# A change to a kernel

A Trainium2 kernel in Tile. Each change is traced through the code before it is run; then its result is given, and at the end why.

## The inputs

From the reference program:

~~~python
D_MODEL = 1024
BATCH = 1
SEQ = 512
DEPTH = 2
HEAD_DIM = 64
ROT_DIM = HEAD_DIM // 4
ROPE_THETA = 500000.0
A_HEADS = (D_MODEL // 2) // (2 * HEAD_DIM)
B_HEADS = (D_MODEL // 2) // HEAD_DIM
KV_LORA = D_MODEL // 4
IDX_HEADS = 4
IDX_DIM = 64
TOPK_MAX = 256
QBLOCK = 128
C_WIDTH = D_MODEL // 2
CONV_W = 3
POOL_WINDOWS = (2, 4, 8, 16)
POOL_WIDTH = D_MODEL // 2
POOL_GROUP = POOL_WIDTH // len(POOL_WINDOWS)
MEM_LEN = 256
X_HEADS = 4
X_HEAD_DIM = D_MODEL // 8
D_FF = 4 * D_MODEL
EPS = 1e-6
N_EVEN = (DEPTH + 1) // 2
N_ODD = DEPTH // 2
EVEN_SPLITS = (A_HEADS * 2 * HEAD_DIM, A_HEADS * 2 * HEAD_DIM, A_HEADS * 2 * HEAD_DIM,
               B_HEADS * HEAD_DIM, KV_LORA, IDX_HEADS * IDX_DIM, IDX_DIM, IDX_HEADS)
EVEN_IN = sum(EVEN_SPLITS)
ODD_SPLITS = (C_WIDTH, C_WIDTH, C_WIDTH, POOL_WIDTH)
ODD_IN = sum(ODD_SPLITS)
DEPTH_2 = 1
MIX_WIDTH = D_MODEL
MLSTM_WIDTH = MIX_WIDTH // 2
ATTN_WIDTH = MIX_WIDTH - MLSTM_WIDTH
MLSTM_HEADS = 4
MLSTM_QKV_BLOCK = 4
def setup_inputs(seed=0):
    out = dict(first_inputs(seed))
    for name, value in second_inputs(seed + 1).items():
        if name != "x":
            out[name + "_2"] = value
    return out
def setup_inputs(seed=0):
    import zlib
    import numpy as np
    out = dict(_drawn_inputs(seed))
    spreads = {}
    factors = {'g_xattn': 8.0,
     'g_mem': 5.953,
     'gq_x': 8.0,
     'gk_x': 8.0,
     'g_kv_b': 5.274,
     'gq_b': 8.0,
     'gk_b': 7.635,
     'g_kidx': 3.253,
     'pool_scale': 3.425,
     'b_ada_2': 6.75,
     'norm1_g_2': 8.0,
     'conv_b_2': 8.0,
     'b_igate_2': 171.256,
     'b_fgate_2': 3.873,
     'mlstm_norm_g_2': 64.0,
     'mlstm_skip_2': 8.0,
     'q_norm_g_2': 8.0,
     'k_norm_g_2': 8.0,
     'rel_bias_2': 8.0,
     'norm2_g_2': 8.0,
     'b_router_2': 22.88}
    for name, (base, spread) in spreads.items():
        noise = np.random.default_rng([zlib.crc32(name.encode()), seed]).standard_normal(out[name].shape)
        drawn = base * np.exp(spread * noise) if base else spread * noise
        out[name] = jnp.asarray(drawn.astype(out[name].dtype))
    for name, factor in factors.items():
        out[name] = (out[name] * factor).astype(out[name].dtype)
    return out
~~~

## The kernel

This version passes the check below. Parts that the changes do not touch are left out, as marked.

~~~python
# ... lines 1 to 4 stand in the diff
import concourse.tile as tile
from concourse import mybir
from concourse._compat import with_exitstack
F32 = mybir.dt.float32
F32R = mybir.dt.float32r
BF16 = mybir.dt.bfloat16
I32 = mybir.dt.int32
AF = mybir.ActivationFunctionType
OP = mybir.AluOpType
AX = mybir.AxisListType
PSUM = bass.MemoryType.PSUM
DRAM = bass.MemoryType.DRAM
D = 1024
S = 512
KT = D // 128
TT = S // 128
# ... lines 21 to 23 left out
STAGES = ("mix0", "xa0", "mlp0", "mix1", "xa1", "mlp1", "mix2", "moe")
# ... lines 25 to 33 left out
    o, d = 0, {}
    for nm, n in table:
        d[nm] = (o, n)
        o += n
    return d, o
COL, NCOL = offsets(COLS)
ROW, NROW = offsets(ROWS)
class Net:
    def __init__(self, ctx, tc, a, out, stages=STAGES, tap=None):
        self.ctx, self.tc, self.nc = ctx, tc, tc.nc
        self.a, self.out = a, out
        self.stages = stages
        self.tap = tap or (lambda name, t: None)
        self.flip = 0
        self.lo_pool, self.wflip = True, 0
# ... lines 49 to 54 stand in the diff
        self.now += 1
        while True:
            for j, (t, fn) in enumerate(self.due):
                if t <= self.now:
                    del self.due[j]
                    fn()
                    break
            else:
                return
    def drain(self):
        while self.due:
            self.tick()
    def weave(self, main, *others):
        for _ in main:
            for g in others:
                next(g, None)
            self.tick()
    def evac(self, dst, src, scale=None):
        nc = self.nc
        self.flip ^= 1
        if self.flip:
            if scale is None:
                nc.vector.tensor_copy(dst, src)
            else:
                nc.vector.tensor_scalar(dst, src, scale, None, op0=OP.mult)
        else:
            nc.scalar.activation(dst, src, AF.Copy, scale=1.0 if scale is None else scale)
    def split(self, hi, lo, src, scale=None, eng=None):
        nc = self.nc
        eng = eng or nc.vector
        nc.scalar.activation(hi, src, AF.Copy, scale=1.0 if scale is None else scale)
        h = hi.bitcast(F32)
        if scale is None:
            eng.tensor_tensor(lo, src, h, op=OP.subtract)
        else:
            eng.scalar_tensor_tensor(lo, src, scale, h, op0=OP.mult, op1=OP.subtract)
    def mm3(self, ps, lh, ll, rh, rl, start, stop):
        mm = self.nc.tensor.matmul
        mm(ps, lh, rh, start=start, stop=False)
        mm(ps, lh, rl, start=False, stop=False)
        mm(ps, ll, rh, start=False, stop=stop)
    def bank(self, shape, name):
        return self.ps.tile(shape, F32, tag="mm", name=name, bufs=6)
    def small(self, shape, tag, bufs=None):
        return self.sm.tile(shape, F32, tag=tag, name=tag, bufs=bufs)
    def wload(self, ap, kt, c):
# ... lines 101 to 103 left out
        for w in ap:
            n = w.shape[1]
# ... lines 106 to 110 left out
        self.split(hi, lo, raw, eng=nc.gpsimd if self.lo_pool and self.wflip else nc.vector)
        return hi, lo
    def log_exp(self):
        self.tc.keep_in_program_order(self.nc.scalar.add_instruction(mybir.InstLoadActFuncSet(
            name=self.nc.get_next_instruction_name(), act_func_set_id=6, engine=mybir.EngineType.Activation,
            ins=[], outs=[])))
    def rsqrt(self, v, n, scale=None):
        nc = self.nc
        p = v.shape[0]
# ... lines 120 to 129 left out
    def proj_tok(self, xh, xl, w, n, done, tiles=TT, kt=KT, group=TT):
        half = max(1, CH // n)
        w = w if isinstance(w, list) else [w]
        ws = [self.wload([v[k * 128:min(k + half, kt) * 128] for v in w], min(half, kt - k), n)
              for k in range(0, kt, half)]
        for g in range(0, tiles, group):
            ps = {i: self.bank([128, n], "mm_tok") for i in range(g, min(g + group, tiles))}
            for c, (wh, wl) in enumerate(ws):
                for i, p in ps.items():
                    o = slice(i * 128, (i + 1) * 128)
                    for j in range(min(half, kt - c * half)):
                        k = c * half + j
                        self.mm3(p, xh[:, k, o], xl[:, k, o], wh[:, j], wl[:, j], k == 0, k == kt - 1)
                    if c == len(ws) - 1:
                        done(i, p)
                yield
    def proj_feat(self, xh, xl, w, m, kt=KT, n=S):
        per = max(1, CH // (kt * 128))
        for c in range(0, m, per):
            g = min(per, m - c)
            wh, wl = self.wload([w[:, c * 128:(c + g) * 128]], kt, g * 128)
            for j in range(g):
                ps = self.bank([128, n], "mm_feat")
                s = slice(j * 128, (j + 1) * 128)
                for k in range(kt):
                    self.mm3(ps, wh[:, k, s], wl[:, k, s], xh[:, k], xl[:, k], k == 0, k == kt - 1)
                yield c + j, ps
    def transposes(self, blocks, p=128):
        pt = self.ps.tile([128, 4, 128], F32, tag="tp", name="tp")
        for j, b in enumerate(blocks):
            self.nc.tensor.transpose(pt[:, j, :p], b, self.ident[:p, :p])
        return pt
    def bcast_rows(self, cols, n=TT):
        nc = self.nc
        dg = self.wk.tile([128, n, 128], F32, tag="ss", name="diag", bufs=1)
        for t in range(n):
            nc.vector.tensor_scalar(dg[:, t], self.ident, cols[:, t:t + 1], None, op0=OP.mult)
        pb = self.bank([128, n * 128], "mm_bc")
        for t in range(n):
# ... lines 169 to 186 stand in the diff
            xh = self.xs.tile([128, KT, n], F32R, tag="xh", name="xh")
            xl = self.xs.tile([128, KT, n], F32R, tag="xl", name="xl")
        ss = self.squares(src, n, lambda k: self.split(xh[:, k], xl[:, k], src[:, k], gcol[:, k:k + 1]), even)
        rs, rb = self.rms_cols(ss, n, row)
        return xh, xl, rs, rb
    def rms_cols(self, ss, n, row):
        nc = self.nc
        nt = n // 128
        pc = self.ps.tile([128, nt], F32, tag="tp", name="tp_c")
        for t in range(nt):
            nc.tensor.matmul(pc[:, t:t + 1], ss[:, t * 128:(t + 1) * 128], self.ones[:, 0:1], start=True, stop=True)
        v = self.small([128, nt], "rs_v")
        nc.vector.tensor_scalar(v, pc, 1.0 / D, EPS, op0=OP.mult, op1=OP.add)
        r = self.rsqrt(v, nt)
        rs = self.small([128, nt], "rs_c", 2)
        nc.vector.tensor_copy(rs, r)
        rb = None
        if row:
            pb = self.bcast_rows(rs, nt)
            rb = self.wk.tile([128, n], F32, tag="rb", name="rb", bufs=1)
            nc.scalar.copy(rb, pb)
        return rs, rb
    def setup(self):
        nc, tc, ctx, a = self.nc, self.tc, self.ctx, self.a
        pool = lambda name, **k: ctx.enter_context(tc.tile_pool(name=name, **k))
# ... lines 212 to 214 left out
        self.ps = pool("ps", bufs=2, space=PSUM)
        self.xs = pool("xs", bufs=1, side="right")
        self.dense = ctx.enter_context(ExitStack())
        self.wp = self.dense.enter_context(tc.tile_pool(name="wts", bufs=3, side="right"))
        self.wk = self.dense.enter_context(tc.tile_pool(name="work", bufs=2, side="right"))
        self.kvs = ctx.enter_context(ExitStack())
        self.xT = self.res.tile([128, KT, S], F32, name="xT")
        self.par = cp.tile([128, NCOL], F32, name="par")
        nc.scalar.dma_start(self.par, a["par"])
        for k in range(0, KT, 2):
            nc.sync.dma_start(self.xT[:, k:k + 2], a["xT"][k * 128:(k + 2) * 128].rearrange("(k p) s -> p k s", p=128))
        self.ident = cp.tile([128, 128], F32, name="ident")
        nc.scalar.dma_start(self.ident, a["c_ident"])
        self.row = cp.tile([128, NROW], F32, name="row")
        nc.scalar.dma_start(self.row, a["row"].to_broadcast([128, NROW]))
        self.ones = cp.tile([128, 128], F32, name="ones")
        nc.vector.memset(self.ones, 1.0)
        self.identb = cp.tile([128, 128], BF16, name="identb")
        nc.vector.tensor_copy(self.identb, self.ident)
# ... lines 234 to 253 left out
    def add_x(self, m, ps):
        self.nc.vector.tensor_tensor(self.xT[:, m], self.xT[:, m], ps, op=OP.add)
    def rope_tables(self, pool):
# ... lines 257 to 262 left out
        nc.vector.tensor_tensor(ang[:, 0], posf[:, :, None].to_broadcast([128, TT, 8]),
                                self.r("c_inv")[:, None, :].to_broadcast([128, TT, 8]), op=OP.mult)
# ... lines 265 to 267 left out
        c1 = 6.28125
        c2 = float(np.float32(np.round((two_pi - c1) * 2 ** 22) / 2 ** 22))
        c3 = two_pi - c1 - c2
# ... lines 271 to 273 left out
        for c in (c1, c2, c3):
# ... lines 275 to 289 left out
    def rope_gain(self, pool, nm, sin, cos):
# ... lines 291 to 293 left out
        for h in range(2):
            o = slice(8 * h, 8 * h + 8)
            nc.vector.tensor_copy(c[:, :, o], cos)
            nc.vector.tensor_scalar(s[:, :, o], sin, 1.0 if h else -1.0, None, op0=OP.mult)
        if nm in ROW:
            g = self.r(nm)
            nc.vector.tensor_tensor(c, c, g[:, None, :].to_broadcast([128, TT, 16]), op=OP.mult)
            for h in range(2):
                nc.vector.tensor_tensor(s[:, :, 8 * h:8 * h + 8], s[:, :, 8 * h:8 * h + 8],
                                        g[:, None, 8 - 8 * h:16 - 8 * h].to_broadcast([128, TT, 8]), op=OP.mult)
        return c, s
    def rope(self, x, nh, c, s, i, vec=False):
# ... lines 306 to 308 left out
        for h in range(2):
            eng.tensor_tensor(t[:, :, 8 * h:8 * h + 8], x[:, :, 8 - 8 * h:16 - 8 * h],
                              s[:, i, None, 8 * h:8 * h + 8].to_broadcast([128, nh, 8]), op=OP.mult)
        eng.tensor_tensor(u, x[:, :, 0:16], c[:, i, None].to_broadcast([128, nh, 16]), op=OP.mult)
        eng.tensor_tensor(x[:, :, 0:16], t, u, op=OP.add)
    def head_norm(self, dst, ps, nh, e, rs, vec=False):
        nc = self.nc
        sq = self.wk.tile([128, nh * e], F32, tag="sq", name="sq")
        sc = 1.0 if rs is None else rs
        nc.scalar.activation(sq, ps, AF.Square, scale=sc)
        if not vec:
            nc.scalar.activation(dst.rearrange("p h e -> p (h e)"), ps, AF.Copy, scale=sc)
        ss = self.small([128, nh], "hn_s")
        nc.vector.tensor_reduce(ss, sq.rearrange("p (h e) -> p h e", h=nh), axis=AX.X, op=OP.add)
        nc.vector.tensor_scalar(ss, ss, 1.0 / e, EPS, op0=OP.mult, op1=OP.add)
        r = self.rsqrt(ss, nh, rs if vec else None)
        src = ps.rearrange("p (h e) -> p h e", h=nh) if vec else dst
        (nc.vector if vec else nc.gpsimd).tensor_tensor(dst, src, r[:, :, None].to_broadcast([128, nh, e]), op=OP.mult)
    def scores(self, qT, kT, n, mask=None, mask_at=0):
        nc = self.nc
        ps = self.bank([128, n], "at_s")
        nc.tensor.matmul(ps, qT, kT, start=True, stop=True)
        if mask is not None:
            nc.tensor.matmul(ps[:, mask_at:], self.identb, mask, start=False, stop=True, skip_group_check=True)
# ... lines 333 to 336 left out
        nc.vector.tensor_reduce(mx, ps, axis=AX.X, op=OP.max, negate=True)
        p = self.at.tile([128, n], F32, tag="p", name="p", bufs=8)
        nc.scalar.activation(p, ps, AF.Exp, bias=mx, accum_out=sums)
        return p
    def rows_T(self, p, nk):
        pt = self.transposes([p[:, k * 128:(k + 1) * 128] for k in range(nk)])
        PT = self.at.tile([128, 4, 128], F32, tag="pt", name="pt", bufs=3)
        self.evac(PT[:, 0:nk], pt[:, 0:nk])
        return PT
    def even_mixer(self):
        nc, a = self.nc, self.a
        with ExitStack() as c:
            pool = lambda name, **k: c.enter_context(self.tc.tile_pool(name=name, **k))
            self.mp = mp = pool("mix0", bufs=1)
            w = a["w_in_e"][0]
            self.log_exp()
            xh, xl, rs, _ = self.norm(self.g("g_mix", 0, 8), even=True)
            nlam = mp.tile([128, 1], F32, name="nlam")
            with self.tc.tile_pool(name="mix0t", bufs=1) as tp:
                sin, cos = self.rope_tables(tp)
                self.log_exp()
                tab = {nm: self.rope_gain(mp, nm, sin, cos)
                       for nm in ("gq_a", "gk_a", "gq_b", "gk_b", "g_kidx", "one")}
                lv = tp.tile([128, 4, 64], F32, name="lv")
                nc.scalar.dma_start(lv.rearrange("p j e -> p (j e)"), a["lam"].to_broadcast([128, 256]))
                nc.vector.tensor_tensor(lv[:, 0:2], lv[:, 0:2], lv[:, 2:4], op=OP.mult)
                ls = tp.tile([128, 2], F32, name="ls")
# ... lines 364 to 372 left out
            def ckv(i, ps):
# ... lines 374 to 376 left out
                ss = self.small([128, 2], "hn_s")
                sq = self.wk.tile([128, 320], F32, tag="sq", name="sq")
# ... lines 379 to 468 left out
            def attn_a():
                def norm_a(h, po, r0):
# ... lines 471 to 473 left out
                    sq = self.wk.tile([128, TT, 128], F32, tag="sq", name="sq")
# ... lines 475 to 553 left out
            yh = self.xs.tile([128, KT, S], F32R, tag="xh", name="yh")
            yl = self.xs.tile([128, KT, S], F32R, tag="xl", name="yl")
# ... lines 556 to 572 left out
    def mem_kv(self, l, pool, tags):
        nc, a = self.nc, self.a
        kvp = self.kvs.enter_context(self.tc.tile_pool(name=f"kv{l}", bufs=1, side="right"))
# ... lines 576 to 582 left out
        _, _, rs, _ = self.norm(self.g("g_mem", l, 8), src=memT, n=256, xh=mh, xl=ml)
# ... lines 584 to 594 left out
    def cross(self, l):
        nc, a = self.nc, self.a
        with ExitStack() as c:
# ... lines 598 to 608 left out
            xh, xl, rs, _ = self.norm(self.g("g_xattn", l, 8))
            qT = mp.tile([128, 4, S], F32, name="qxT")
            yh = mp.tile([128, 4, S], F32R, name="yxh")
            yl = mp.tile([128, 4, S], F32R, name="yxl")
# ... lines 613 to 661 left out
    def mlp(self, l):
        nc, a = self.nc, self.a
        G = 4
        with self.tc.tile_pool(name=f"mlp{l}", bufs=2) as hp, ExitStack() as c:
# ... lines 666 to 669 left out
            xh, xl, _, rb = self.norm(self.g("g_mlp", l, 8), row=True)
            for f in range(0, 32, G):
                hh = hp.tile([128, G, S], F32R, tag="hh", name="hh")
                hl = hp.tile([128, G, S], F32R, tag="hl", name="hl")
                for j, ps in self.proj_feat(xh, xl, a["w_up"][l][:, f * 128:(f + G) * 128], G):
                    t = self.wk.tile([128, S], F32, tag="sq", name="up")
                    nc.vector.tensor_tensor(t, ps, rb, op=OP.mult)
                    u = self.wk.tile([128, S], F32, tag="hd", name="up2", bufs=4)
                    nc.vector.scalar_tensor_tensor(u, t, 0.0, t, op0=OP.max, op1=OP.mult)
                    self.split(hh[:, j], hl[:, j], u)
                for m, ps in self.proj_feat(hh, hl, a["w_down"][l][f * 128:(f + G) * 128], KT, kt=G):
                    self.add_x(m, ps)
                    if m % 2:
                        next(fill, None)
            for _ in fill:
                pass
            self.lo_pool = True
    def odd_mixer(self):
        nc, a = self.nc, self.a
        with self.tc.tile_pool(name="mix1", bufs=2) as mp:
            cnt = mp.tile([128, 4, 16], F32, name="cnt", bufs=1)
            nc.sync.dma_start(cnt, a["c_cnt"][None].to_broadcast([128, 4, 16]))
            wpool = mp.tile([128, 4, 128], F32, name="wpool", bufs=1)
            nc.sync.dma_start(wpool, a["w_pool"][0].rearrange("g c d -> c g d"))
            xh, xl, _, rb = self.norm(self.g("g_mix", 1, 8), row=True)
            yh = mp.tile([128, KT, S], F32R, name="yh1", bufs=1)
            yl = mp.tile([128, KT, S], F32R, name="yl1", bufs=1)
            w = a["w_in_o"][0]
            def one(c):
                (_, ps), = self.proj_feat(xh, xl, w[:, c * 128:(c + 1) * 128], 1)
                return ps
            for g in range(4):
# ... lines 702 to 715 left out
                def pooled(g=g, p=p):
                    ps = self.bank([128, S], "mm_p")
                    nc.tensor.matmul(ps, wpool[:, g], p, start=True, stop=True)
                    self.split(yh[:, 4 + g], yl[:, 4 + g], ps, self.g("pool_scale")[:, g:g + 1])
# ... lines 720 to 722 left out
            for c in range(4):
# ... lines 724 to 737 left out
                self.split(yh[:, c], yl[:, c], g2)
            self.drain()
            for m, ps in self.proj_feat(yh, yl, a["w_out_o"][0], KT):
                self.add_x(m, ps)
    def modulation(self, mp):
# ... lines 743 to 749 left out
        for g in range(3):
            ps = self.bank([128, 512], "mm_ada")
            for k in range(KT):
                wt = mp.tile([128, 2048], F32, tag="wada", name="wada", bufs=2)
                nc.sync.dma_start(wt, a["w_ada_2"][0, k * 128:(k + 1) * 128, g * 2048:(g + 1) * 2048])
                for j in range(4):
                    nc.tensor.matmul(ps[32 * j:32 * j + 1], cT[:, k:k + 1], wt[:, j * 512:(j + 1) * 512],
                                     start=k == 0, stop=k == KT - 1, skip_group_check=True,
                                     tile_position=(0, 32 * j))
                yield
            row = mp.tile([1, 2048], F32, tag="mrow", name="mrow")
            for q in range(4):
                self.evac(row[:, q * 512:(q + 1) * 512], ps[32 * q:32 * q + 1])
            yield
            pm = self.ps.tile([128, 16], F32, tag="tp", name="tp_m")
            for j in range(16):
                nc.tensor.matmul(pm[:, j:j + 1], row[:, j * 128:(j + 1) * 128], self.ones[0:1, 0:1],
                                 start=True, stop=True, skip_group_check=True)
            o = slice(16 * g, 16 * g + 16)
            nc.vector.tensor_tensor(mod[:, o], pm, self.g("b_ada_2")[:, o], op=OP.add)
    def norm_mod(self, gcol, i):
# ... lines 771 to 774 left out
        ss = self.squares(self.xT)
        _, rb = self.rms_cols(ss, S, True)
        xh = self.xs.tile([128, KT, S], F32R, tag="xh", name="xh")
        xl = self.xs.tile([128, KT, S], F32R, tag="xl", name="xl")
        for k in range(KT):
            t = self.wk.tile([128, S], F32, tag="sq", name="nm")
            nc.scalar.activation(t, self.xT[:, k], AF.Copy, scale=gs[:, k:k + 1])
            (nc.gpsimd if k % 2 else nc.vector).tensor_tensor(t, t, rb, op=OP.mult)
            nc.scalar.activation(xh[:, k], t, AF.Identity, bias=sh[:, k:k + 1])
            nc.vector.scalar_tensor_tensor(xl[:, k], t, sh[:, k:k + 1], xh[:, k].bitcast(F32),
                                           op0=OP.add, op1=OP.subtract)
        return xh, xl
    def mixer2(self):
        nc, a, tc = self.nc, self.a, self.tc
        self.log_exp()
        if self.mod is None:
            with tc.tile_pool(name="mod", bufs=1) as p:
                for _ in self.modulation(p):
                    pass
        with ExitStack() as c:
            pool = lambda name, **k: c.enter_context(tc.tile_pool(name=name, **k))
            mp = pool("mix2", bufs=1)
            dp = pool("mix2d", bufs=1, space=DRAM)
            tbd = dp.tile([8, 1024], F32, name="tbd")
            with tc.tile_pool(name="bias", bufs=1) as bp:
# ... lines 800 to 805 left out
                for j in range(2):
                    ps = self.bank([8, 512], "mm_b")
                    nc.tensor.matmul(ps, rel, hot[:, j * 512:(j + 1) * 512], start=True, stop=True)
                    self.evac(tb[:, j * 512:(j + 1) * 512], ps)
                nc.sync.dma_start(tbd, tb)
            xh, xl = self.norm_mod(self.g("norm1_g_2"), 0)
# ... lines 812 to 815 left out
            c2 = ExitStack()
            ap = c2.enter_context(tc.tile_pool(name="mix2b", bufs=1))
            self.at = c2.enter_context(tc.tile_pool(name="mix2a", bufs=2))
# ... lines 819 to 822 left out
            def part(off, nh, first):
                def done(i, ps):
                    o = slice(i * 128, (i + 1) * 128)
                    if off:
                        pg = ps[:, 0:16].rearrange("p (d g h) -> p d g h", d=2, g=2)
                        dg = gt[:, i].rearrange("p (d g h) -> p d g h", d=2, g=2)
                        for j, nm in enumerate(("b_igate_2", "b_fgate_2")):
                            nc.vector.tensor_tensor(dg[:, :, j], pg[:, :, j],
                                                    self.r(nm).rearrange("p (d h) -> p d h", d=2), op=OP.add)
                    if nh:
                        t = self.wk.tile([128, nh, 64], F32, tag="hd", name="hd", bufs=4)
                        self.head_norm(t, ps[:, off:off + nh * 64], nh, 64, None)
                        def turn():
                            pt = self.transposes([t[:, 2 * j:2 * j + 2].rearrange("p h e -> p (h e)")
                                                  for j in range(nh // 2)])
                            for j in range(nh // 2):
                                b = first // 2 + j
                                dst, g = (qT, "q_norm_g_2") if b < 4 else (kT, "k_norm_g_2")
                                self.evac(dst[:, b % 4, o], pt[:, j], self.g(g))
                        self.later(2, turn)
                    if first == 12:
                        self.evac(v[:, i, 0:128], ps[:, 256:384])
                    if first == 16:
                        self.evac(v[:, i, 128:512], ps)
                return done
            for c0, n, off, nh, first in lay:
                self.weave(self.proj_tok(xh, xl, w[:, c0:c0 + n], n, part(off, nh, first)))
            nc.vector.memset(xm[:, :, 0:2], 0.0)
            nc.vector.memset(xm[:, :, 2 + S:], 0.0)
            for m, ps in self.proj_feat(xh, xl, w[:, 0:1024], 8):
                if m < 4:
                    self.evac(xm[:, m, 2:2 + S], ps)
                else:
                    nc.scalar.activation(og[:, m - 4], ps, AF.Sigmoid)
                self.tick()
            self.drain()
            yh = self.xs.tile([128, KT, S], F32R, tag="xh", name="yh")
            yl = self.xs.tile([128, KT, S], F32R, tag="xl", name="yl")
# ... lines 861 to 869 stand in the diff
            pool = lambda name, **k: c.enter_context(tc.tile_pool(name=name, **k))
            lp = pool("mlstm", bufs=1)
            l2 = pool("mlstm2", bufs=2)
            E = lp.tile([128, 3, 4, 4], F32, name="E")
            for j, nm in enumerate(("w_q_blk_2", "w_k_blk_2", "w_v_blk_2")):
                nc.sync.dma_start(E[:, j], a[nm][0].rearrange("(c b) i j -> (b i) c j", c=4))
            bm = lp.tile([128, 32], F32, name="bm")
            nc.sync.dma_start(bm, a["c_bd"])
            bd = lp.tile([128, 3, 4, 128], F32, name="bd")
            for j in range(3):
                for h in range(4):
                    nc.vector.tensor_tensor(bd[:, j, h].rearrange("p (b j) -> p b j", j=4),
                                            E[:, j, h, None].to_broadcast([128, 32, 4]),
                                            bm[:, :, None].to_broadcast([128, 32, 4]), op=OP.mult)
# ... lines 884 to 887 left out
            for h in range(4):
                t = self.wk.tile([128, S], F32, tag="hd", name="cv", bufs=4)
# ... lines 890 to 894 left out
            for t in range(TT):
# ... lines 896 to 899 left out
                self.evac(v[:, t, :, 0:128], ps)
# ... lines 901 to 929 left out
            pc = self.ps.tile([128, 2, 2, TT, 4], F32, tag="tp", name="tp_c")
            for d in range(2):
                nc.tensor.matmul(pc[:, 0, d].rearrange("p t h -> p (t h)"), tri[:, d],
                                 lf[:, d].rearrange("p t h -> p (t h)"), start=True, stop=True)
                nc.tensor.matmul(pc[:, 1, d].rearrange("p t h -> p (t h)"), self.ones,
# ... lines 935 to 946 left out
            for d in range(2):
                pb = self.ps.tile([4, S], F32, tag="mm", bufs=6, name="mm_rb")
                pa = self.ps.tile([4, S], F32, tag="mm", bufs=6, name="mm_ra")
                for t in range(TT):
                    o = slice(t * 128, (t + 1) * 128)
                    nc.tensor.matmul(pb[:, o], lf[:, d, t], tri[:, d], start=True, stop=True, skip_group_check=True)
                    nc.tensor.matmul(pa[:, o], ig[:, d, t], self.ident, start=True, stop=False, skip_group_check=True)
                    nc.tensor.matmul(pa[:, o], nlf[:, d, t], tri[:, d], start=False, stop=True, skip_group_check=True)
                ar = l2.tile([4, S], F32, tag="ar", name="ar")
                nc.vector.tensor_copy(ar, pa)
                for n in range(TT):
                    t = n if d == 0 else TT - 1 - n
                    o = slice(t * 128, (t + 1) * 128)
                    rev = slice(None) if d == 0 else slice(None, None, -1)
                    src = ar[:, o][:, rev]
                    dst = mr[:, d, o][:, rev]
                    nc.vector.tensor_tensor_scan(dst, src, src, un[:, d, n:n + 1], OP.max, OP.max)
                    end = (t + 1) * 128 - 1 if d == 0 else t * 128
                    nc.vector.tensor_tensor(un[:, d, n + 1:n + 2], mr[:, d, end:end + 1], pb[:, end:end + 1], op=OP.add)
            pm = self.ps.tile([128, 2, TT, 4], F32, tag="tp", name="tp_m")
            for d in range(2):
                for t in range(TT):
                    nc.tensor.matmul(pm[:, d, t], mr[:, d, t * 128:(t + 1) * 128], self.ident[0:4, 0:4],
                                     start=True, stop=True, skip_group_check=True)
# ... lines 971 to 975 left out
            nc.vector.tensor_scalar(sel, self.ident[0:4, 0:4, None].to_broadcast([4, 4, 128]), -1.0, None, op0=OP.mult)
            for h in range(4):
                nm = l2.tile([128, 2, S], F32, tag="nm", name="nmr")
                for d in range(2):
                    ps = self.ps.tile([128, S], F32, tag="mm", bufs=6, name="mm_nm")
                    nc.tensor.matmul(ps, sel[:, h], mr[:, d], start=True, stop=True)
                    self.evac(nm[:, d], ps)
                qT = l2.tile([128, S], F32, tag="qm", name="qmT")
                kT = l2.tile([128, S], F32, tag="km", name="kmT")
                for j, dst, sc in ((0, qT, None), (1, kT, 128 ** -0.5)):
                    ps = self.ps.tile([128, S], F32, tag="mm", bufs=6, name="mm_bd")
                    nc.tensor.matmul(ps, bd[:, j, h], xc[:, h], start=True, stop=True)
                    self.evac(dst, ps, sc)
# ... lines 989 to 1010 left out
                ss = self.sm.tile([128, TT], F32, tag="ml_s", name="ml_s")
                for t in range(TT):
                    po = self.ps.tile([128, 2, 129], F32, tag="mm", bufs=6, name="mm_lo")
                    for d in range(2):
                        js = range(t, TT) if d else range(t + 1)
                        for j in js:
                            blk = P[j][:, t if d else j + 1 + t - j]
                            nc.tensor.matmul(po[:, d], blk, v[:, j, h], start=j == js[0], stop=j == js[-1],
                                             skip_group_check=True)
# ... lines 1020 to 1026 left out
                    sq = l2.tile([128, 128], F32, tag="zd", name="sqh")
                    nc.scalar.activation(sq, hm[:, t], AF.Square, accum_out=ss[:, t:t + 1])
                vv = self.sm.tile([128, TT], F32, tag="ml_v", name="ml_v")
                nc.vector.tensor_scalar(vv, ss, 1.0 / 128, EPS, op0=OP.mult, op1=OP.add)
                r = self.rsqrt(vv, TT)
                nc.vector.tensor_tensor(hm, hm, r[:, :, None].to_broadcast([128, TT, 128]), op=OP.mult)
                pt = self.transposes([hm[:, t] for t in range(TT)])
                y = self.wk.tile([128, S], F32, tag="hd", name="ym", bufs=4)
# ... lines 1035 to 1038 left out
                self.split(yh[:, h], yl[:, h], y)
    def dilated(self, qT, kT, v, tbd, yh, yl):
        nc = self.nc
        d = tbd[:]
        with self.tc.tile_pool(name="dil", bufs=2) as lp:
# ... lines 1044 to 1047 left out
            for hp in range(4):
                po = [self.ps.tile([128, S], F32, tag="mm", bufs=6, name="mm_o") for m in range(2)]
                T = []
                for m in range(2):
# ... lines 1052 to 1056 left out
                    self.split(th, tl, tr)
                    T.append((th, tl))
                for i in range(TT):
                    o = slice(i * 128, (i + 1) * 128)
                    s = slice(384 - i * 128, 896 - i * 128)
                    PT = []
                    for m in range(2):
                        b = slice(64 * m, 64 * m + 64)
# ... lines 1065 to 1067 left out
                        nc.tensor.matmul(ps, idr, T[m][1][:, s], start=False, stop=True)
                        sums = self.small([128, 1], "b_s", 6)
                        p = self.exp_rows(ps, S, sums)
                        rr = self.sm.tile([128, 1], F32, tag="b_r", name="b_r")
                        nc.vector.reciprocal(rr, sums)
                        nc.vector.tensor_scalar(p, p, rr, None, op0=OP.mult)
                        PT.append(self.rows_T(p, TT))
                    for k in range(TT):
                        for m in range(2):
                            e = (2 * hp + m) * 64
                            q = slice(64 * m, 64 * m + 64)
                            nc.tensor.matmul(po[m][q, o], v[:, k, e:e + 64], PT[m][:, k],
                                             start=k == 0, stop=k == TT - 1, skip_group_check=True)
                for m in range(2):
                    q = slice(64 * m, 64 * m + 64)
# ... lines 1083 to 1098 stand in the diff
        wr = mo.tile([128, KT, E], F32, name="wr_r")
        nc.scalar.dma_start(wr, a["w_router_2"][0].rearrange("(k p) e -> p k e", p=128))
        wg = mo.tile([128, KT, E], F32, name="wr_g")
        nc.vector.tensor_tensor(wg, wr, gs[:, :, None].to_broadcast([128, KT, E]), op=OP.mult)
        nc.vector.tensor_tensor(wr, wr, sh[:, :, None].to_broadcast([128, KT, E]), op=OP.mult)
        pb = self.bank([128, KT * E], "mm_rb")
        nc.tensor.matmul(pb, self.ones, wr.rearrange("p k e -> p (k e)"), start=True, stop=True)
        bias = mo.tile([128, E], F32, name="rbias")
        nc.vector.tensor_reduce(bias, pb.rearrange("p (k e) -> p e k", k=KT), axis=AX.X, op=OP.add)
# ... lines 1108 to 1125 stand in the diff
        nc.vector.tensor_tensor(lg, lg, mx[:, :, None].to_broadcast([128, TT, E]), op=OP.subtract)
        nc.scalar.activation(lg, lg, AF.Exp)
        nc.vector.tensor_reduce(mx, lg, axis=AX.X, op=OP.add)
        nc.vector.reciprocal(mx, mx)
        aff = mo.tile([128, TT, E], F32, name="aff")
        nc.vector.tensor_tensor(aff, lg, mx[:, :, None].to_broadcast([128, TT, E]), op=OP.mult)
# ... lines 1132 to 1144 stand in the diff
        for t in range(TT):
# ... lines 1146 to 1154 stand in the diff
                pt = pt.rearrange("p j c -> p (j c)")
                raw = ep.tile([128, 512], F32, tag="hid", name="raw")
                o = slice(k * 128, (k + 4) * 128)
# ... lines 1158 to 1208 stand in the diff
                ps = [self.bank([128, 512], "mm_e") for _ in range(2)]
                for k in range(0, KT, 2):
                    r = slice(k * 128, (k + 2) * 128)
                    wg = weight(a["w_gate_2"][0, e][r, f:f + 1024], 2, 1024)
                    wu = weight(a["w_up_2"][0, e][r, f:f + 1024], 2, 1024)
                    for j in range(2):
                        for i in range(2):
                            s = slice(i * 512, (i + 1) * 512)
                            nc.tensor.matmul(ps[i][0:64], cur[:, k + j, sl], wg[:, j, s], start=k + j == 0,
                                             stop=k + j == KT - 1, skip_group_check=True)
                            nc.tensor.matmul(ps[i][64:128], cur[:, k + j, sl], wu[:, j, s], start=k + j == 0,
                                             stop=k + j == KT - 1, skip_group_check=True)
                for i in range(2):
                    hid = ep.tile([128, 512], F32, tag="hid", name="hid")
                    nc.scalar.activation(hid[64:128], ps[i][0:64], AF.Silu)
                    nc.vector.tensor_tensor(hid[64:128], hid[64:128], ps[i][64:128], op=OP.mult)
                    pt = self.ps.tile([128, 4, CAP], F32, tag="tp", name="tp_h")
# ... lines 1226 to 1235 stand in the diff
                for j in range(2):
                    for i in range(2):
                        nc.tensor.matmul(po[64 * i:64 * i + 64], hT[:, f + j], wd[:, j, i * 512:(i + 1) * 512],
                                         start=f + j == 0, stop=f + j == 15, skip_group_check=True)
# ... lines 1240 to 1253 stand in the diff
                        nc.sync.dma_start(self.out[m * 128:(m + 1) * 128], self.xT[:, m])
    def run(self):
# ... lines 1256 to 1262 stand in the diff
def bucket_table():
    half, exact = 16, 8
    t = np.zeros((33, 1024), np.float32)
    for c in range(1023):
        d = c - 511
        n = abs(d)
        if n < exact:
            b = n
        else:
            r = np.log(np.float32(n) / np.float32(exact)) / np.float32(math.log(1024 / exact))
            b = min(exact + int(np.float32(r) * np.float32(half - exact)), half - 1)
        t[b + (half if d > 0 else 0), c] = 1.0
        m = (n <= 64) + (d % 4 == 0 and n <= 256) + (d % 16 == 0 and n <= 1024)
        t[32, c] = math.log(m) if m else NEG
# ... lines 1277 to 1286 left out
def layout(inputs):
    f = lambda nm: np.asarray(inputs[nm] if nm in inputs else CONSTS[nm])
    rows = []
    for nm, n in COLS:
        v = f(nm).reshape(-1)
        rows.append(np.concatenate([v, v] if nm in TWICE else [v]).reshape(n, 128))
    out = {
        "par": np.concatenate(rows).T,
        "row": np.concatenate([f(nm).reshape(-1)[:n] for nm, n in ROWS])[None],
        "lam": np.concatenate([f(nm).reshape(-1) for nm in LAM])[None],
        "xT": f("x")[0].T,
# ... lines 1298 to 1300 left out
    used = {nm for nm, _ in COLS + ROWS} | set(LAM) | {"x", "mem", "positions"}
# ... lines 1302 to 1304 left out
def tile_net(ctx, tc, a, out, **kw):
    Net(ctx, tc, a, out, **kw).run()
def kernel(**inputs):
    import concourse.bacc as _bacc
    from concourse.bass_utils import run_bass_kernel_spmd as _run
    nc = _bacc.Bacc("TRN2", target_bir_lowering=False, num_devices=1)
    arrays, aps = {}, {}
    for name, x in layout(inputs).items():
        arrays[f"in_{name}_dram"] = x
        aps[name] = nc.dram_tensor(f"in_{name}_dram", x.shape, mybir.dt.from_np(x.dtype), kind="ExternalInput").ap()
    out = nc.dram_tensor("out_0_dram", (D, S), F32, kind="ExternalOutput").ap()
# ... lines 1316 to 1319 left out
~~~

## The check

Each version is built for the chip and then run in the instruction-level simulator with its race detector on. The run must end, and the outputs must be finite and agree with the reference within bounds. A version can fail by a data race, a semaphore race, a deadlock, NaN or inf, wrong values, a read of memory that it has not written, or a refusal by the build. The simulator fills memory that was never written with NaN and refuses most reads of bytes that still belong to an earlier tile. Tile gives a tile its slot at its first write; tiles of one tag take their slots in the order in which the code first writes them, while other ready work may be reordered; a deadlock over slots is found when the kernel is built. The race detector takes semaphore waits and drains, with what follows from them, as order. Queue order serves between TensorE's matmuls and transposes, except in the row-tile case below; on another engine it does not order a compute instruction's write after an earlier compute instruction's read, whatever the distance. It also counts as data races, when nothing orders them, two engines on one PSUM bank and 32-partition quadrant, reads included; two matmuls from different row tiles of one tiling mode into one bank and quadrant; and two Pool instructions in which different Q7 cores both read or both write the same 16 partitions, the cores being counted from each operand's start partition. A wait on an engine's compute instruction covers its earlier compute instructions. Most reads of SBUF or PSUM bytes last written under another tensor's name are refused, padding included.

## Change 1, to the kernel above

~~~diff
--- before.py
+++ after.py
@@ -1,4 +1,5 @@
 import math
+from collections import deque
 from contextlib import ExitStack
 import numpy as np
 import concourse.bass as bass
@@ -49,6 +50,7 @@
         self.now, self.due = 0, []
         self.kv = {}
         self.mod = None
+        self.experts = self.moe() if stages == ["moe"] else iter(())
     def later(self, n, fn):
         self.due.append((self.now + n, fn))
     def tick(self):
@@ -169,18 +171,20 @@
             nc.tensor.matmul(pb[:, t * 128:(t + 1) * 128], self.ones, dg[:, t], start=True, stop=True)
         return pb
     def squares(self, src, n=S, step=None, even=False):
-        nc = self.nc
         ss = self.wk.tile([128, n], F32, tag="ss", name="ss", bufs=1)
         for k in range(KT):
             if step:
                 step(k)
-            if k == 0:
-                nc.scalar.activation(ss, src[:, k], AF.Square)
-            else:
-                sq = self.wk.tile([128, n], F32, tag="sq", name="sq")
-                nc.scalar.activation(sq, src[:, k], AF.Square)
-                (nc.vector if k == KT - 1 or even and k % 2 else nc.gpsimd).tensor_tensor(ss, ss, sq, op=OP.add)
+            self.square(ss, src[:, k], k, even)
         return ss
+    def square(self, ss, src, k, even=False):
+        nc = self.nc
+        if k == 0:
+            nc.scalar.activation(ss, src, AF.Square)
+        else:
+            sq = self.wk.tile(list(ss.shape), F32, tag="sq", name="sq")
+            nc.scalar.activation(sq, src, AF.Square)
+            (nc.vector if k == KT - 1 or even and k % 2 else nc.gpsimd).tensor_tensor(ss, ss, sq, op=OP.add)
     def norm(self, gcol, row=False, src=None, n=S, xh=None, xl=None, even=False):
         src = self.xT if src is None else src
         if xh is None:
@@ -861,9 +865,12 @@
             self.dilated(qT, kT, v, tbd, yh, yl)
             c2.close()
             self.mlstm(mp, gt, xm, og, yh, yl)
+        if "moe" in self.stages:
+            self.experts = self.moe()
         for m, ps in self.proj_feat(yh, yl, a["w_out_2"][0], KT):
             nc.vector.scalar_tensor_tensor(self.xT[:, m], ps, self.mod[:, 16 + m:17 + m], self.xT[:, m],
                                            op0=OP.mult, op1=OP.add)
+            next(self.experts, None)
     def mlstm(self, mp, gt, xm, og, yh, yl):
         nc, a, tc = self.nc, self.a, self.tc
         with ExitStack() as c:
@@ -1083,16 +1090,14 @@
                     self.split(yh[q, 4 + hp], yl[q, 4 + hp], po[m][q])
     def moe(self):
         nc, a, tc, ctx = self.nc, self.a, self.tc, self.ctx
-        E, CAP, NW = 16, 64, 9
+        E, CAP, NW = 16, 64, (11, 1, 3)
         if self.mod is None:
             with tc.tile_pool(name="mod", bufs=1) as p:
                 for _ in self.modulation(p):
                     pass
-        left = lambda name, **k: ctx.enter_context(tc.tile_pool(name=name, **k))
-        mo = left("moe", bufs=1)
-        wpool = left("expw", bufs=NW)
-        gsl = mo.tile([128, E // 2], F32, name="gsl")
-        self.log_exp()
+        pool = lambda name, n, **k: ctx.enter_context(tc.tile_pool(name=name, bufs=n, **k))
+        mo = pool("moe", 1)
+        wpool = [pool("expw", NW[0])]
         sh, sc = self.mod[:, 24:32], self.mod[:, 32:40]
         gs = mo.tile([128, KT], F32, name="gs2")
         nc.vector.scalar_tensor_tensor(gs, sc, 1.0, self.g("norm2_g_2"), op0=OP.add, op1=OP.mult)
@@ -1108,18 +1113,28 @@
         nc.vector.tensor_tensor(bias, bias, self.r("b_router_2"), op=OP.add)
         io = mo.tile([128, CAP], F32, name="io")
         nc.gpsimd.iota(io, pattern=[[1, CAP]], base=1, channel_multiplier=0, allow_small_or_imprecise_dtypes=True)
-        pl = self.bank([E, S], "mm_r")
+        self.log_exp()
+        yield
+        pl = self.bank([128, TT, E], "mm_r")
+        none = mo.tile([128, TT * E], F32, name="none")
+        nc.vector.memset(none, 0.0)
+        nc.tensor.matmul(pl.rearrange("p t e -> p (t e)"), self.ones, none, start=True, stop=False,
+                         skip_group_check=True)
+        ss = self.wk.tile([128, S], F32, tag="ss", name="ss", bufs=1)
         for k in range(KT):
-            nc.tensor.matmul(pl, wg[:, k], self.xT[:, k], start=k == 0, stop=k == KT - 1)
-        rs, _ = self.rms_cols(self.squares(self.xT), S, False)
+            self.square(ss, self.xT[:, k], k)
+            for t in range(TT):
+                nc.tensor.matmul(pl[:, t], self.xT[:, k, t * 128:(t + 1) * 128], wg[:, k], start=False,
+                                 stop=k == KT - 1, skip_group_check=True)
+            yield
+        rs, _ = self.rms_cols(ss, S, False)
         self.dense.close()
-        wa = mo.tile([E, S], F32, name="wa")
-        nc.vector.tensor_copy(wa, pl)
-        pt = self.bank([128, TT, E], "mm_l")
-        for t in range(TT):
-            nc.tensor.transpose(pt[:, t], wa[:, t * 128:(t + 1) * 128], self.ident[:E, :E])
+        ep = pool("exp", 2, side="right")
+        wpool.append(pool("expwb", NW[1], side="right"))
+        early = ctx.enter_context(ExitStack())
+        wpool.append(early.enter_context(tc.tile_pool(name="expwc", bufs=NW[2], side="right")))
         lg = mo.tile([128, TT, E], F32, name="lg")
-        nc.vector.tensor_tensor(lg, pt, rs[:, :, None].to_broadcast([128, TT, E]), op=OP.mult)
+        nc.vector.tensor_tensor(lg, pl, rs[:, :, None].to_broadcast([128, TT, E]), op=OP.mult)
         nc.vector.tensor_tensor(lg, lg, bias[:, None].to_broadcast([128, TT, E]), op=OP.add)
         mx = mo.tile([128, TT], F32, name="lmx")
         nc.vector.tensor_reduce(mx, lg, axis=AX.X, op=OP.max)
@@ -1132,13 +1147,14 @@
         pt = self.bank([E, S], "mm_a")
         for t in range(TT):
             nc.tensor.transpose(pt[:, t * 128:(t + 1) * 128], aff[:, t], self.ident)
+        wa = mo.tile([E, S], F32, name="wa")
         nc.vector.tensor_copy(wa, pt)
         for _ in range(CAP // 8):
             m8 = self.small([E, 8], "m8")
             nc.vector.max(out=m8, in_=wa)
             nc.vector.match_replace(out=wa, in_to_replace=m8, in_values=wa, imm_value=-1.0)
         nc.vector.tensor_scalar(wa, wa, 0.0, None, op0=OP.is_lt)
-        q = mo.tile([E, S], F32, name="slots")
+        q = ep.tile([128, 512], F32, tag="hid", name="slots")[0:E]
         nc.vector.tensor_tensor_scan(q, wa, wa, 0.0, OP.add, OP.bypass)
         nc.vector.tensor_tensor(q, q, wa, op=OP.mult)
         pt = self.bank([128, TT, E], "mm_k")
@@ -1146,9 +1162,8 @@
             nc.tensor.transpose(pt[:, t], q[:, t * 128:(t + 1) * 128], self.ident[:E, :E])
         qt = mo.tile([128, TT, E], F32, name="qt")
         nc.vector.tensor_copy(qt, pt)
-        ep = ctx.enter_context(tc.tile_pool(name="exp", bufs=2, side="right"))
-        hh = ep.tile([128, TT, D], F32R, name="hh2", bufs=1)
-        hl = ep.tile([128, TT, D], F32R, name="hl2", bufs=1)
+        hh = self.xs.tile([128, TT, D], F32R, tag="xh", name="hh2")
+        hl = self.xs.tile([128, TT, D], F32R, tag="xl", name="hl2")
         for t in range(TT):
             for k in range(0, KT, 4):
                 pt = self.transposes([self.xT[:, k + j, t * 128:(t + 1) * 128] for j in range(4)])
@@ -1158,51 +1173,50 @@
                 nc.scalar.activation(raw, pt, AF.Copy, scale=rs[:, t:t + 1])
                 nc.scalar.activation(hh[:, t, o], pt, AF.Copy, scale=rs[:, t:t + 1])
                 nc.gpsimd.tensor_tensor(hl[:, t, o], raw, hh[:, t, o].bitcast(F32), op=OP.subtract)
-        G = self.xs.tile([128, TT, E, CAP], F32R, tag="xh", name="G")
-        Gf = G.rearrange("p t e s -> p t (e s)")
-        GT = self.xs.tile([128, E // 2, S], F32R, tag="xl", name="GT")
-        def gather(b):
+        def gather(b, xg):
+            G = ep.tile([128, TT, 4, CAP], F32R, tag="G", name="G")
             for t in range(TT):
-                nc.vector.tensor_tensor(G[:, t, 4 * b:4 * b + 4],
-                                        qt[:, t, 4 * b:4 * b + 4, None].to_broadcast([128, 4, CAP]),
+                nc.vector.tensor_tensor(G[:, t], qt[:, t, 4 * b:4 * b + 4, None].to_broadcast([128, 4, CAP]),
                                         io[:, None].to_broadcast([128, 4, CAP]), op=OP.is_equal)
-            xg = ep.tile([128, KT, 256], F32, tag="xg", name="xg")
-            s = slice(b * 256, (b + 1) * 256)
+            Gf = G.rearrange("p t e s -> p t (e s)")
             for k in range(KT):
                 ps = self.bank([128, 256], "mm_g")
                 c1 = slice(k * 128, (k + 1) * 128)
                 for t in range(TT):
-                    nc.tensor.matmul(ps, hh[:, t, c1], Gf[:, t, s], start=t == 0, stop=False)
-                    nc.tensor.matmul(ps, hl[:, t, c1], Gf[:, t, s], start=False, stop=t == TT - 1)
+                    nc.tensor.matmul(ps, hh[:, t, c1], Gf[:, t], start=t == 0, stop=False)
+                    nc.tensor.matmul(ps, hl[:, t, c1], Gf[:, t], start=False, stop=t == TT - 1)
                 if k % 2:
                     nc.scalar.activation(xg[:, k], ps, AF.Identity, scale=gs[:, k:k + 1], bias=sh[:, k:k + 1])
                 else:
                     nc.vector.tensor_scalar(xg[:, k], ps, gs[:, k:k + 1], sh[:, k:k + 1], op0=OP.mult, op1=OP.add)
-            return xg
-        def gates(b):
-            pg = self.ps.tile([128, 2, 2], F32, tag="tp", name="tp_g")
-            for j in range(2):
-                p = 2 * b + j
-                sp = slice(p * 128, (p + 1) * 128)
-                for t in range(TT):
-                    nc.tensor.matmul(pg[:, j], Gf[:, t, sp].bitcast(F32), aff[:, t, 2 * p:2 * p + 2],
-                                     start=t == 0, stop=t == TT - 1)
-                pt = self.transposes([Gf[:, t, sp].bitcast(F32) for t in range(TT)])
-                self.evac(GT[:, p], pt.rearrange("p j c -> p (j c)"))
+            return Gf.bitcast(F32)
+        def slots(p, Gf):
+            sp = slice(p % 2 * 128, (p % 2 + 1) * 128)
+            pg = self.ps.tile([128, 2], F32, tag="tp", name="tp_g")
+            for t in range(TT):
+                nc.tensor.matmul(pg, Gf[:, t, sp], aff[:, t, 2 * p:2 * p + 2], start=t == 0, stop=t == TT - 1)
+            gate = mo.tile([128, 1], F32, tag="gate", name="gate")
             for h in range(2):
                 o = slice(64 * h, 64 * h + 64)
-                nc.vector.tensor_copy(gsl[o, 2 * b:2 * b + 2], pg[o, :, h])
+                nc.vector.tensor_copy(gate[o], pg[o, h:h + 1])
+            GT = ep2.tile([128, S], F32R, tag="GT", name="GT", bufs=2)
+            self.evac(GT, self.transposes([Gf[:, t, sp] for t in range(TT)]).rearrange("p j c -> p (j c)"))
+            return gate, GT
+        n = 0
         def weight(ap, rows, cols):
-            t = wpool.tile([128, rows, cols], F32, tag="w", name="we")
+            nonlocal n
+            m = n if n < sum(NW) else (n - sum(NW)) % sum(NW[:2])
+            n += 1
+            pool = wpool[sum(m >= sum(NW[:j]) for j in (1, 2))]
+            t = pool.tile([128, rows, cols], F32, tag="w", name="we")
             nc.sync.dma_start(t, ap.rearrange("(k p) f -> p k f", p=128))
             return t
-        xg = gather(0)
+        xg = ep.tile([128, KT, 256], F32, tag="xg", name="xg", bufs=1)
+        Gf = gather(0, xg)
         for e in range(E):
             p, b = e // 2, slice(64 * (e % 2), 64 * (e % 2) + 64)
             if e % 4 == 0:
-                cur = xg
-            if e % 2 == 0:
-                y = ep.tile([128, D], F32, tag="y", name="y", bufs=1)
+                cur, cG = xg, Gf
             sl = slice(e % 4 * CAP, (e % 4 + 1) * CAP)
             hT = ep.tile([128, 16, CAP], F32, tag="hT", name="hT")
             for f in range(0, 2048, 1024):
@@ -1226,10 +1240,15 @@
                     for j in range(4):
                         nc.tensor.transpose(pt[:, j], hid[64:128, j * 128:(j + 1) * 128], self.ident[64:128, 64:128])
                     self.evac(hT[:, f // 128 + 4 * i:f // 128 + 4 * i + 4], pt)
-            if e % 4 == 0:
-                gates(e // 4)
+            if e == 0:
+                early.close()
+                ep2 = pool("exp2", 1, side="right")
             if e % 4 == 1 and e < 12:
-                xg = gather(e // 4 + 1)
+                xg = (ep if e == 5 else ep2).tile([128, KT, 256], F32, tag="xg", name="xg", bufs=1)
+                Gf = gather(e // 4 + 1, xg)
+            if e % 2 == 0:
+                gate, GT = slots(p, cG)
+                y = ep2.tile([128, D], F32, tag="y", name="y")
             po = self.bank([128, 512], "mm_d")
             for f in range(0, 16, 2):
                 wd = weight(a["w_down_2"][0, e][f * 128:(f + 2) * 128], 2, D)
@@ -1240,14 +1259,14 @@
             for i in range(2):
                 nc.scalar.activation(y[b, i * 512:(i + 1) * 512], po[64 * i:64 * i + 64], AF.Copy)
             if e % 2:
-                yh = ep.tile([128, D], F32R, tag="yh", name="yeh", bufs=1)
-                yl = ep.tile([128, D], F32R, tag="yl", name="yel", bufs=1)
-                self.split(yh, yl, y, gsl[:, p:p + 1])
+                yh = ep2.tile([128, D], F32R, tag="yh", name="yeh")
+                yl = ep2.tile([128, D], F32R, tag="yl", name="yel")
+                self.split(yh, yl, y, gate)
                 for m in range(KT):
                     o = slice(m * 128, (m + 1) * 128)
                     ps = self.bank([128, S], "mm_y")
-                    nc.tensor.matmul(ps, yh[:, o], GT[:, p], start=True, stop=False)
-                    nc.tensor.matmul(ps, yl[:, o], GT[:, p], start=False, stop=True)
+                    nc.tensor.matmul(ps, yh[:, o], GT, start=True, stop=False)
+                    nc.tensor.matmul(ps, yl[:, o], GT, start=False, stop=True)
                     nc.vector.scalar_tensor_tensor(self.xT[:, m], ps, self.mod[:, 40 + m:41 + m], self.xT[:, m],
                                                    op0=OP.mult, op1=OP.add)
                     if e == E - 1:
@@ -1256,7 +1275,7 @@
         self.setup()
         for st, f in (("mix0", self.even_mixer), ("xa0", lambda: self.cross(0)), ("mlp0", lambda: self.mlp(0)),
                       ("mix1", self.odd_mixer), ("xa1", lambda: self.cross(1)), ("mlp1", lambda: self.mlp(1)),
-                      ("mix2", self.mixer2), ("moe", self.moe)):
+                      ("mix2", self.mixer2), ("moe", lambda: deque(self.experts, 0))):
             if st in self.stages:
                 f()
                 self.tap("x_" + st, self.xT)
~~~

### Trace

1. Hunks in order.
 - Import of `deque`.
 - `self.experts` in `__init__`.
 - `squares` split into `square`, with work tags "ss" and "sq" unchanged.
 - `mixer2` creates the generator and advances it once per `m` of the output projection.
 - `moe` becomes a generator: `NW` is a tuple, weight pools are "expw" (left, 11), "expwb" (right, 1) and "expwc" (right, 3), `gsl` is dropped and `log_exp` moved.
 - Router logits go straight into `pl` [128,4,16] in one "mm" bank, preceded by a zero matmul.
 - `wa` is written once, and `q` moves to a "hid" slot.
 - `hh`/`hl` move to xs tags "xh"/"xl".
 - `G` becomes one tile per four experts (tag "G", 2), `GT` one per pair, and `gate` replaces `gsl`.
 - `weight` picks a pool by counter. `early.close()` and `exp2` are new; `xg` alternates pools.
 - `run` drains the generator.

2. Does the interleaving read `xT` before its last update? The `for m, ps` loop sits at the method's own indentation, outside `with ExitStack() as c`, so mix2 is already closed when "moe" and "expw" open on the left. At m=0, `xT[:,0]` is updated and `next` runs the set-up to the first `yield`. At m=1, `xT[:,1]` is updated and the generator allocates `pl` and `ss`, then handles k=0. At m=4 it handles k=3. At m=7 it handles k=6 and stops at that yield. k=7 runs only from `deque(self.experts, 0)` in the "moe" stage, after `xT[:,7]`. Each chunk is read at least one trip after its final write is traced, and Tile derives the read-after-write waits. Closed.

3. Are the stage paths sound? The default tuple contains "moe", so `mixer2` sets `self.experts`. For `["moe"]` alone, `__init__` makes the generator, whose body does not start until drained, after `setup`. The lambda in `run` reads `self.experts` when called. Fine.

4. Are the `pl` accumulation bits right? `matmul(pl..., self.ones, none, start=True, stop=False)` writes 64 columns over all 128 partitions. The Trainium skill's PSUM page says such a matmul clears bits over the bank and written quadrants, then sets the bits it writes. All 64 columns hold 0 with bits set. Every later matmul is `start=False`, hence adds: for t=0..3 into columns 16t..16t+15, k=0..7. Had each t used `start=True`, it would have cleared its neighbours' bits; the zero matmul avoids that. Other matmuls in between use other banks. `none` is memset first. Shapes: stationary `xT[:, k, 128 tokens]`, moving `wg[:, k]` [128,16], output [128,16]. `lg` reads `pl` (PSUM) with `rs` (SBUF): one PSUM input, legal on VectorE. Closed.

5. Can `pl` starve the "mm" tag? It holds one of six banks from m=1 until `lg`. `proj_feat` releases each bank after its `scalar_tensor_tensor`, leaving five to circulate. `pb` of the set-up is released by the bias reduction. In `lg`'s neighbourhood "mm_a" and "mm_k" are short-lived. `rms_cols` uses "tp". No cycle.

6. Work tags: "ss" has one slot. Between its first write at k=0 and `rms_cols`, the interleaved code is `proj_feat` with its wload and split, and the loop's `scalar_tensor_tensor` on `xT[:, m]`; the printed lines of these take no "ss". "sq" shapes are [128,512] as before. `self.dense.close()` comes after the last use of wk and wp, with `proj_feat` exhausted.

7. Activation tables: `log_exp` now precedes the first yield. What follows on ScalarE up to `rsqrt` is Copy and Square. The skill's ScalarE page says a back-end pass places a load before every activation that needs one. No wrong-table path shows.

8. `q = ep.tile(...)[0:E]`: `ep` is opened just after `dense.close()`, before this line. The scan writes 16 partitions, and only those are read. Its slot then serves `raw` and `hid` after the transposes into "mm_k" finish. Each `hid` read covers partitions 64–127, which the Silu writes. Closed.

9. `hh`/`hl` in xs: [128,4,1024] is 16 KiB, equal to [128,8,512]. Their first write waits for the release of `yh`/`yl`, whose readers are the projection's matmuls, all traced earlier. Nothing else takes "xh"/"xl" afterwards, since G and GT have moved.

10. Does any weight use "expwc" after its closure? e=0: two f, four k, two tiles each, so 16 calls, n=0..15. n=0..10 go to pool 0, n=11 to pool 1, n=12..14 to pool 2. n=15 gives (15−15)%12=0, pool 0. Then `early.close()`. Later m lies in 0..11, so only pools 0 and 1. n=12,13 are read at f=1024, k=4, and n=14 at k=6, all traced before `exp2` opens over those bytes. "expwc" is the top of the right stack, so closing order holds.

11. `xg` and `G` lifetimes: xg0 in `ep`, xg1 (e=1) in `ep2`, xg2 (e=5) in `ep`, xg3 (e=9) in `ep2`. `cur` changes at e=4, 8, 12. xg2 overwrites xg0 after e=3's matmuls; xg3 overwrites xg1 after e=7's. G has two slots: G2 at e=5 needs G0, last read by `slots(1, cG)` at e=2; G3 at e=9 needs G1, last read at e=6. No tile waits on something traced after it.

12. `slots` indices: p=0 uses columns 0–127 of the group, p=1 128–255, p=2 0–127 of G1, p=7 128–255 of G3. `pg` rows 0–63 belong to expert 2p (column 0) and rows 64–127 to 2p+1 (column 1); `gate[o]` takes `pg[o, h:h+1]`. Both halves are written before `split` reads at odd e. `gate` has one slot; the next write comes after that split. `GT` has two slots, and `ep2` exists before `slots(0)`. Bitcasting the whole view keeps element size and shape.

13. y: written rows 0–63 at even e and 64–127 at odd e, then split; single slot, next write at e+2. `yh` and `yl` are read by eight matmul pairs before reuse. Closed.

14. Space. "exp" is hid 4 + G 8 + xg 8 + hT 8 = 28 KiB; "expwb" is 8; "expwc" is 24. "exp2" is xg 8 + GT 4 + y 4 + yh 4 + yl 4 = 24, exactly what was freed. Weights, exp and xs now make 88+28+8+24+32 = 180 KiB, against 72+72+32 = 176 before; the moe pool loses about 1.8 KiB (`slots` goes, `none` arrives). Net growth is about 2 KiB there. While dense is open, "expw" is 16 KiB larger; `CH` and the wload tiles are left out, so that total cannot be formed. This remains the one open place.

15. Weighing: no race, starvation or index fault was found. The riskiest new access is `pl` accumulating with `start=False` among other matmuls; it is closed by the zero matmul with `start=True` over all 64 columns. The residual doubt is SBUF space with dense open. The forecast is a pass.

Verdict before the run: it passes the check (chance of passing: 80 in 100).

### Result

The version passed the check.

## Why change 1 passed

A near version was refused by the build:

~~~text
ValueError: Not enough space for pool "expwc" with 24 kb per partition, max_allocated=0 in MemoryType.SB. There was 2.4375 kb per partition left
  Pool allocated at kernel.py:1131
  line 1332, in kernel: tile_net(tc, aps, out)
~~~

From that version to this one:

~~~diff
--- before.py
+++ after.py
@@ -1117,9 +1117,13 @@
         yield
         pl = self.bank([128, TT, E], "mm_r")
+        none = mo.tile([128, TT * E], F32, name="none")
+        nc.vector.memset(none, 0.0)
+        nc.tensor.matmul(pl.rearrange("p t e -> p (t e)"), self.ones, none, start=True, stop=False,
+                         skip_group_check=True)
         ss = self.wk.tile([128, S], F32, tag="ss", name="ss", bufs=1)
         for k in range(KT):
             self.square(ss, self.xT[:, k], k)
             for t in range(TT):
-                nc.tensor.matmul(pl[:, t], self.xT[:, k, t * 128:(t + 1) * 128], wg[:, k], start=k == 0,
+                nc.tensor.matmul(pl[:, t], self.xT[:, k, t * 128:(t + 1) * 128], wg[:, k], start=False,
                                  stop=k == KT - 1, skip_group_check=True)
             yield
@@ -1208,5 +1212,5 @@
             nc.sync.dma_start(t, ap.rearrange("(k p) f -> p k f", p=128))
             return t
-        xg = ep.tile([128, KT, 256], F32, name="xg0", bufs=1)
+        xg = ep.tile([128, KT, 256], F32, tag="xg", name="xg", bufs=1)
         Gf = gather(0, xg)
         for e in range(E):
@@ -1241,5 +1245,5 @@
                 ep2 = pool("exp2", 1, side="right")
             if e % 4 == 1 and e < 12:
-                xg = (ep if e % 8 else ep2).tile([128, KT, 256], F32, name=f"xg{e // 4 + 1}", bufs=1)
+                xg = (ep if e == 5 else ep2).tile([128, KT, 256], F32, tag="xg", name="xg", bufs=1)
                 Gf = gather(e // 4 + 1, xg)
             if e % 2 == 0:
~~~

Space is the tightest place. When "expwc" opens, the left stack holds "expw" and the moe pool above the pools of `setup`, and the right holds xs, "exp" and "expwb". Here the `xg` tiles carry `tag="xg"` with `bufs=1`, and `(ep if e == 5 else ep2)` puts groups 0 and 2 in one "exp" slot and groups 1 and 3 in one "exp2" slot. So "exp" is hid 4, G 8, xg 8, hT 8: 28 KiB.

The near version gave the tiles separate names and no tag, and `e % 8` is 1, 5, 1 at e=1, 5, 9, so none went to `ep2`. Four 8 KiB tiles, each name with its own slot, make "exp" 52 KiB; the `xg` lines are the only ones of the diff that free space. The message reports 2.4375 KiB left for a 24 KiB pool. Returning 24 KiB and taking 0.25 for `none` leaves about 26.19, so "expwc" fits with about 2.19 spare. The alternation also matters: group 1 is gathered at e=1 while `cur` is still read through e=3.

The near version had a second fault, not run: `start=k == 0` for each t clears the bank's bits, so at k=1 columns of t=0, 1, 2 are overwritten and lose k=0 (PSUM page). Here the zero matmul over all 64 columns and `start=False` prevent it.

On a chip. No chip run of this version is shown, and a pass in the simulator leaves that open.

The trace in hindsight. The forecast was right. No step that carries the forecast is found false. Step 1's "`wa` is written once" holds only for the copy from PSUM: `match_replace` and the `is_lt` line still rewrite `wa` in place. Step 4 decided the values: 64 zeroed columns with bits set, then adds only. Steps 11 and 14 carry the space: one `xg` in each pool, "exp" 28 KiB, "exp2" 24 equal to the freed "expwc". Recounted: 88+28+8+24+32 = 180 against 72+72+32 = 176. Step 14 did not say that the shared tag holds "exp" at 28, the point the near version's message turns on. Its open doubt, the total with dense still open, rested on the left-out `CH` and wload lines; the pass settles that the build found room. Step 6 rested partly on printed lines of wload alone.

To carry over. When tiles of successive groups are spread over pools, evaluate the pool selector at each real index and count `bufs` slots per distinct tag or name before summing space; when column groups that are open at once share a PSUM bank on the same partitions, check that only one matmul starts the bank there.
